# A change to a kernel

A Trainium2 kernel in raw Bass. Each change is traced through the code before it is run; then its result is given, and at the end why.

## The inputs

From the reference program:

~~~python
D_MODEL = 1024
BATCH = 1
SEQ = 256
DEPTH = 2
D_POOL = D_MODEL // 2
POOL_WINDOWS = (2, 4, 8, 16)
N_POOL_GROUPS = len(POOL_WINDOWS)
POOL_GROUP = D_POOL // N_POOL_GROUPS
D_ATTN = D_MODEL // 2
HEAD_DIM = 64
N_HEADS = D_ATTN // HEAD_DIM
DILATED_PATTERNS = ((128, 1), (512, 4), (2048, 16))
Q_BLOCK = 128
D_IN = D_POOL + 3 * D_ATTN
D_FF = 2816
N_EXPERTS = 8
TOP_K = 2
D_FF_EXPERT = 3584
EPS = 1e-6
N_DENSE = (DEPTH + 1) // 2
N_MOE = DEPTH // 2
D_MIX = D_MODEL
N_HEADS_A = 4
N_HEADS_B = 4
N_HEADS_C = D_MIX // HEAD_DIM - N_HEADS_A - N_HEADS_B
ROPE_DIM = HEAD_DIM // 4
ROPE_THETA = 500000.0
MOBA_BLOCK = 256
MOBA_TOPK = 3
DSA_TOPK = 256
IDX_HEADS = 8
IDX_DIM = 64
N_MOD = 9
RMS_EPS = 1e-6
NEG = -1e30
D_IN_2 = sum(SPLIT_SIZES)
_drawn_inputs = setup_inputs
def setup_inputs(seed=0):
    out = dict(first_inputs(seed))
    for name, value in second_inputs(seed + 1).items():
        if name != "x":
            out[name + "_2"] = value
    return out
def setup_inputs(seed=0):
    import zlib
    import numpy as np
    out = dict(_drawn_inputs(seed))
    spreads = {}
    factors = {'b_ada_2': 2.671, 'norm_g_2': 2.771, 'qk_g_2': 8.0, 'out_g_2': 4.263}
    for name, (base, spread) in spreads.items():
        noise = np.random.default_rng([zlib.crc32(name.encode()), seed]).standard_normal(out[name].shape)
        drawn = base * np.exp(spread * noise) if base else spread * noise
        out[name] = __import__('jax').numpy.asarray(drawn.astype(out[name].dtype))
    for name, factor in factors.items():
        out[name] = (out[name] * factor).astype(out[name].dtype)
    return out
~~~

## The kernel

This version passes the check below. Parts that the changes do not touch are left out, as marked.

~~~python
from contextlib import ExitStack
import concourse.bass as bass
import numpy as np
from concourse import mybir
P = 128
T = 256
D = 1024
KB = D // P
TT = T // P
D_FF = 2816
D_FFX = 3584
NE = 8
IDX = 8
NS = 4
TILE = 3072
# ... lines 16 to 43 left out
STREAM = [IN1, OUTP, FF, IN1, OUTP, NE * FX] + [FF, IN2, OUTP, FF] * 2
STARTS = [sum(STREAM[:i]) for i in range(len(STREAM) + 1)]
N_TILES = STARTS[-1]
IN_STAGE = (0, 3, 7, 11)
FFN_STAGE = (2, 5, 6, 9, 10, 13)
MOE_STAGE = 5
HEADS = {0: 0, 1: 2, 2: 3, 5: 6, 6: 7, 7: 9, 8: 10, 9: 11, 10: 13}
HEAD_AT = {n: i for i, n in enumerate(HEADS)}
SECOND_AT = {n: i for i, n in enumerate(n for n in HEADS if HEADS[n] in FFN_STAGE)}
# ... lines 53 to 55 left out
NORM_AFTER = {0: 2, 2: 6, 3: 8, 4: 9}
SPLITS = [STARTS[i] - (STREAM[MOE_STAGE] if i > MOE_STAGE else 0) for i in range(len(STREAM) + 1)]
# ... lines 58 to 76 left out
def build(nc, x_in, wstream, astream, crow, wpool, wrouter, vectors, consts, out):
# ... lines 78 to 83 left out
    with ctx:
# ... lines 85 to 89 left out
        w_hi, w_lo = w_parts[:, 0], w_parts[:, 1]
        ring = sb("ring", [P, NS, TILE])
# ... lines 92 to 122 left out
        ada_w = proj[:, 0:ADA_SLOTS * D // T, :].rearrange("p k t -> p (k t)").rearrange(
            "p (s n) -> p s n", s=ADA_SLOTS)
        silu_row = vtok[:, 0, 0:D]
        htok = vtok[:, :, 0:D]
        up_hi, up_lo = w_hi[:, :, 0:2 * D], w_lo[:, :, 0:2 * D]
        he_hi, he_lo = (w[:, :, 2 * D:3 * D].rearrange("p b (k c) -> p b k c", k=KB) for w in (w_hi, w_lo))
# ... lines 129 to 175 left out
        second_hi = sem("second_hi")
        second_lo = sem("second_lo")
# ... lines 178 to 277 left out
        def moe_tile(n):
            return (STARTS[MOE_STAGE] + n) % NS, 16 * ((STARTS[MOE_STAGE] + n) // NS + 1)
# ... lines 280 to 303 left out
        def unit_tile(m, u):
            i, _, _, last = UNITS[m // 2][u]
            return SPLITS[IN_STAGE[m]] + i, last
# ... lines 307 to 322 left out
        def head_part(n, half):
            if HEADS[n] in FFN_STAGE:
                return slice(half * D, (half + 1) * D)
# ... lines 326 to 329 left out
        def head_half(n, k):
            if HEADS[n] not in FFN_STAGE and n:
# ... lines 332 to 335 left out
        for stage in Y_STAGE:
            if stage == MOE_STAGE:
                continue
            for k in range(KB):
                last = k == KB - 1 or (stage not in FFN_STAGE and k % FB == FB - 1)
                done += not last
                Y_COUNT[stage, k] = (last, SPLITS[stage + 1] if stage in FFN_STAGE
                                     else SPLITS[stage] + k // FB + 1) if last else (last, done)
        block = ctx.enter_context(nc.Block())
        @block.sync
        def _(sp):
            def load(s, i):
                sp.dma_start(ring[:, s, :], wstream[i]).then_inc(tile_in[s], 16)
# ... lines 349 to 357 left out
            with nc.sync.Fori(1, rounds) as r:
                for s in range(NS):
                    sp.wait_ge(tile_used, r * NS + (s - NS + 1))
                    sp.dma_start(ring[:, s, :], wstream[bass.ds(r * NS + s, 1), :, :]
# ... lines 362 to 370 left out
        def _(pool):
# ... lines 372 to 396 left out
            def windows(m):
                pool.wait_ge(in_copied, UNITS_BEFORE[m] + 4)
                if m == 0:
                    pool.wait_ge(consts_loaded, 16 * 3)
                src = upad
                for i, step in enumerate((1, 2, 4, 8)):
                    dst = win[i % 2]
                    after(pool, "pool", nc.gpsimd.tensor_tensor(
                        dst[:, i:4, 16:16 + T], src[:, i:4, 16:16 + T],
                        src[:, i:4, 16 - step:16 - step + T], ALU.add))
                    after(pool, "pool", nc.gpsimd.tensor_scalar(
                        sq[:, i, 16:T], dst[:, i, 32:16 + T], 0.5 / step, None, ALU.mult))
                    after(pool, "pool", nc.gpsimd.tensor_tensor(
                        sq[:, i, 0:16], dst[:, i, 16:32], C("invcnt")[:, i * 16:(i + 1) * 16], ALU.mult))
                    src = dst
                nc.gpsimd.tensor_tensor(sq[:, 0:4, :], sq[:, 0:4, :], upad[:, :, 16:16 + T],
                                        ALU.subtract).then_inc(d_ready, 1)
            def ropes(m):
                n = len(PAIRS) * (m - 2)
                for i, (b, w) in enumerate(PAIRS):
                    pool.wait_ge(rot_ready, n + i + 1)
                    nc.gpsimd.tensor_tensor(proj[:, b:b + w, :], proj[:, b:b + w, :],
                                            C("cos").unsqueeze(1).broadcast_to([P, w, T]), ALU.mult)\
                        .then_inc(cos_ready, 1)
            def sticks(m):
                n = 8 * (m - 2)
                for h in range(10):
                    if h < 8:
                        pool.wait_ge(sp_ready, n + h + 1)
                        nc.gpsimd.tensor_tensor(st_d[:, h % 2, 2, :], st_d[:, h % 2, 0, :],
                                                C("strict"), ALU.mult).then_inc(spm_ready, 1)
                    if h > 1:
                        g = h - 2
                        pool.wait_ge(a_exp, n + g + 1)
                        nc.gpsimd.tensor_tensor(st_d[:, g % 2, 3, :], st_d[:, g % 2, 3, :],
                                                C("strict"), ALU.mult).then_inc(a_ready, 1)
            norm(0)
            windows(0)
            pool.wait_ge(as_ready, KB * (SPLIT_INPUTS.index("c0") + 1))
            row()
            ada_first(0)
            norm(1)
            ada_rest(0)
            norm(2)
            windows(1)
            norm(3)
            norm(5)
            pool.wait_ge(x_ready, KB * 4)
            row()
            ada_first(1)
            ada_rest(1)
            norm(6)
            ropes(2)
            sticks(2)
            pool.wait_ge(as_ready, KB * (SPLIT_INPUTS.index("c2") + 1))
            row()
            ada_first(2)
            norm(7)
            ada_rest(2)
            ada_first(3)
            norm(8)
            ada_rest(3)
            norm(9)
            ropes(3)
            sticks(3)
            norm(10)
        @block.scalar
        def _(act):
            act.wait_ge(x_loaded, 16 * 2)
            act.wait_ge(const_set, 4)
            def head(n, half, unused=True):
                stage, at = HEADS[n], head_part(n, half)
                q = SPLITS[stage]
                act.wait_ge(tile_in[STARTS[stage] % NS], 16 * (STARTS[stage] // NS + 1))
                if q >= 2 and unused:
                    act.wait_ge(split_used, q - 1)
                nc.scalar.activation(w_hi[:, q % 2, at], ring[:, STARTS[stage] % NS, at], ACT.Copy)\
                    .then_inc(head_hi, 1)
            def norm(n):
                early = n in NORM_AFTER.values()
                if n in HEADS and n and not early:
                    head(n, 0)
                    head(n, 1)
# ... lines 480 to 485 stand in the diff
                                         scale=both[:, KB + k:KB + k + 1] if n == 5 else D ** -0.5)\
# ... lines 487 to 493 stand in the diff
                                     bias=both[:, 3 * KB:3 * KB + 1] if n == 5 else V("eps")).then_inc(std_ready, 1)
                if n == 3:
                    act.wait_ge(both_squares, 1)
                    nc.scalar.activation(both[:, KB:2 * KB], both[:, 0:KB], ACT.Sqrt).then_inc(both_roots, 1)
                if n == 5:
                    final_squares(0)
                if n in HEADS:
                    if n == 0:
                        head(n, 0)
                        head(n, 1)
                    act.sem_inc(hi_ready, 1 if HEADS[n] in FFN_STAGE else 2)
                if n < 3:
                    split_input(f"n{n}", hT, h_ready, KB * n)
                elif n >= 5:
                    for k in range(KB):
                        act.wait_ge(normed, KB * (n - 5) + k + 1)
                        if k == 0:
                            act.wait_ge(mod_done, MOD_BATCH[n])
                        shift = mod[:, (n - 5) // 3, 3 * ((n - 5) % 3) * KB + k:
                                    3 * ((n - 5) % 3) * KB + k + 1]
                        nc.scalar.activation(a_hi[:, k, :], sq[:, k, :], ACT.Identity, bias=shift)\
                            .then_inc(ah_ready, 1)
                    if n == 5:
                        final_squares(4)
                if n in HEADS:
                    stage = HEADS[n]
                    if stage in FFN_STAGE:
                        second(n, 1).then_inc(hi_ready, 1)
                    else:
                        hi_tile(stage, 1)
            def final_squares(k0):
                for k in range(k0, k0 + 4):
                    nc.scalar.activation(hT[:, k, :], xT[:, k, :], ACT.Square).then_inc(final_sq, 1)
            def second(n, half):
                stage, at = HEADS[n], slice(half * D, (half + 1) * D)
                r, q = (STARTS[stage] + 1) % NS, (SPLITS[stage] + 1) % 2
                act.wait_ge(split_used, SPLITS[stage])
                act.wait_ge(tile_in[r], 16 * ((STARTS[stage] + 1) // NS + 1))
                return nc.scalar.activation(w_hi[:, q, at], ring[:, r, at], ACT.Copy)
            def split_input(name, src, ready, before):
                for k in range(KB):
                    act.wait_ge(ready, before + k + 1)
                    nc.scalar.activation(a_hi[:, k, :], src[:, k, :], ACT.Copy).then_inc(ah_ready, 1)
            def hi(stage, i, a, b):
                act.wait_ge(tile_in[(STARTS[stage] + i) % NS], 16 * ((STARTS[stage] + i) // NS + 1))
                q = SPLITS[stage] + i
                nc.scalar.activation(w_hi[:, q % 2, a:b], ring[:, (STARTS[stage] + i) % NS, a:b], ACT.Copy)\
                    .then_inc(hi_ready, 1)
            def hi_tile(stage, i):
                if i < STREAM[stage]:
                    for h in range(2):
                        hi_half(stage, i, h)
            def hi_half(stage, i, h):
                q = SPLITS[stage] + i
                if q >= 2:
                    act.wait_ge(split_used, q - 1)
                hi(stage, i, h * TILE // 2, (h + 1) * TILE // 2)
            def hi_outproj(stage):
                for i in range(2, OUTP):
                    hi_tile(stage, i)
            def in_copies(m, first=0, end=None):
                if m < 2 and not first:
                    nc.scalar.preload_act_table_set("natural_log_exp_and_others")
                stage = IN_STAGE[m]
                for n, (i, kind, at, last) in list(enumerate(UNITS[m // 2]))[first:end]:
                    bank = unit_bank(m, n)
                    wait_unit(act, m, n)
                    if kind == "v":
                        cols, (v, tt) = IN_COLS[m // 2], at
                        a, b = sum(cols[:v]), sum(cols[:v + 1])
                        nc.scalar.activation(vtok[:, tt, a:b], ps[:, bank, 0:b - a], ACT.Copy)\
                            .then_inc(in_copied, 1)
                    else:
                        if m < 2 and at < 4:
                            dst, scale = upad[:, at, 16:16 + T], 1.0
                        else:
                            isq = (4 <= at < 8) if m < 2 else (13 <= at < 17)
                            dst, scale = proj[:, at, :], (HD ** -0.5 if isq else 1.0)
                        nc.scalar.activation(dst, ps[:, bank, 0:T], ACT.Copy, scale=scale).then_inc(in_copied, 1)
                    if last:
# ... lines 574 to 719 left out
            def ffn(f, n):
                base, stage = chunks_before(f), FFN_STAGE[f]
                q0, i0 = SPLITS[stage], STARTS[stage]
                def chunk(c, r=0, last=False):
                    s, nx = (i0 + c) % NS, (i0 + c + 1) % NS
                    rt_ = 16 // NS
                    if c and not last:
                        act.wait_ge(gu_ready, r + (base + c))
                        act.wait_ge(tile_in[nx], r * rt_ + 16 * ((i0 + c + 1) // NS + 1))
                        nc.scalar.activation(w_hi[:, (q0 + c + 1) % 2, 0:UP], ring[:, nx, 0:UP], ACT.Copy)\
                            .then_inc(hi_ready, 1)
                    if last and f in NORM_AFTER:
                        act.wait_ge(gu_ready, base + c)
                        for half in range(2 if HEADS[NORM_AFTER[f]] in FFN_STAGE else 1):
# ... lines 734 to 736 left out
                    nc.scalar.activation(w_hi[:, (q0 + c) % 2, UP:TILE], ring[:, s, UP:TILE], ACT.Copy)\
# ... lines 738 to 749 left out
                for c in range(lead, n - 1):
                    chunk(c)
                    if f == 2 and c == FINAL_AT:
                        act.wait_ge(final_ss, 1)
                        nc.scalar.activation(norm_s[:, 0, :], SS[:, T:2 * T], ACT.Sqrt, scale=1.0 / D, bias=V("eps"))\
                            .then_inc(final_std, 1)
                chunk(n - 1, last=True)
            def up_hi_half(n, r, half):
                s, n_in = moe_tile(n)
                act.wait_ge(tile_in[s], r * (16 * FX // NS) + n_in)
                nc.scalar.activation(up_hi[:, n % 2, half * D:(half + 1) * D], ring[:, s, half * D:(half + 1) * D],
                                     ACT.Copy).then_inc(xup_hi, 1)
            def down_hi(n, r):
                s, n_in = moe_tile(n)
                act.wait_ge(tile_in[s], r * (16 * FX // NS) + n_in)
                nc.scalar.activation(wd_hi[:, n % 2, :], ring[:, s, UP:TILE], ACT.Copy).then_inc(xdown_hi, 1)
            def moe_first():
                act.wait_ge(split_used, SPLITS[MOE_STAGE])
# ... lines 768 to 781 left out
                nc.scalar.activation(he_hi[:, n_e % 2, 4 * half:4 * half + 4, :],
                                     ps[:, bank, :].rearrange("p (k c) -> p k c", k=4), ACT.Copy)\
                    .then_inc(xg_hi, 1)
            def moe_fast():
                def expert(n_e, r, last=False):
                    for c in range(FX):
                        n = n_e * FX + c
                        act.wait_ge(xup_done, r * FX + (n + 1))
                        act.wait_ge(xmul_ready, r * FX + (n + 1))
                        nc.scalar.activation(sg[:, n % 2, 0:P], ps[:, 4 + n % 2, 0:P], ACT.Silu)\
                            .then_inc(xsilu_ready, 1)
                        if not (last and c >= FX - 2):
                            up_hi_half(n + 2, r, 0)
                        if not (last and c == FX - 1):
                            act.wait_ge(xdown_done, r * FX + (n + 2))
                            down_hi(n + 1, r)
                        act.wait_ge(xturn_ready, r * FX + (n + 3))
                        nc.scalar.activation(hid_hi[:, n % 2, 0:CAP], ps[:, 6, 0:CAP], ACT.Copy)\
                            .then_inc(xhid_hi, 1)
                        if not (last and c >= FX - 2):
                            up_hi_half(n + 2, r, 1)
                        if n_e and c < 2:
                            act.wait_ge(xdown_done, r * FX + (n_e * FX + 2))
                            nc.scalar.activation(ye[:, c * 512:(c + 1) * 512],
                                                 ps[:, 2 * ((n_e - 1) % 2) + c, :], ACT.Copy).then_inc(ye_ready, 1)
                        for half in range(2):
                            if not last and c == GATHER[half] + 1:
                                tokens(n_e + 1, r, half, 7)
                        if n_e == 0 and c - 1 in TURN:
                            i = TURN.index(c - 1)
                            act.wait_ge(gp_ready, i + 1)
                            nc.scalar.activation(scatter[:, 2 * i:2 * i + 2, :],
                                                 ps[:, 7, :].rearrange("p (e t) -> p e t", e=2),
                                                 ACT.Copy).then_inc(gp_copied, 1)
                expert(0, 0)
                for n_e in range(1, NE - 1):
                    expert(n_e, 0)
                expert(NE - 1, 0, last=True)
                act.wait_ge(xdown_done, NE * FX + 2)
                for c in range(2):
                    nc.scalar.activation(ye[:, c * 512:(c + 1) * 512], ps[:, 2 * ((NE - 1) % 2) + c, :], ACT.Copy)\
                        .then_inc(ye_ready, 1)
            def moe():
                tokens(0, 0, 0, 6)
                tokens(0, 0, 1, 7)
                act.wait_ge(wide_ready, 1)
                is_wide = nc.scalar.value_load(wide[0:1, 0:1], min_val=0, max_val=1)
                with nc.scalar.If(is_wide == 0):
                    moe_fast()
                with nc.scalar.Else():
                    moe_wide()
            norm(0)
            mixer1(0)
            norm(1)
            ffn(0, FF)
            norm(2)
            mixer1(1)
            norm(3)
            moe_first()
            for i in range(4):
                act.wait_ge(ht_ready, i + 1)
                nc.scalar.activation(htok[:, i // 2, (i % 2) * 512:(i % 2 + 1) * 512], ps[:, 4 + i % 2, :],
                                     ACT.Copy).then_inc(ht_copied, 1)
            act.wait_ge(route_exp_in, 1)
            nc.scalar.activation(rt[:, 8, :, 0:1], rt[:, 7, :, 0:1], ACT.Exp).then_inc(route_exp, 1)
            moe()
            for l in range(2):
                norm(5 + 3 * l)
                ffn(2 + 2 * l, FF)
                norm(6 + 3 * l)
                mixer2(2 + l)
                norm(7 + 3 * l)
                ffn(3 + 2 * l, FF)
        @block.vector
        def _(dve):
            dve.wait_ge(x_loaded, 16 * 2)
            dve.wait_ge(const_set, 4)
            def head(n, half):
                at = head_part(n, half)
                r, q = STARTS[HEADS[n]] % NS, SPLITS[HEADS[n]] % 2
# ... lines 862 to 867 stand in the diff
                    e = SPLIT_INPUTS.index(f"n{n}")
                elif n < 3:
                    e = SPLIT_INPUTS.index(f"n{n}")
                if n == 5:
                    head(n, 0)
# ... lines 873 to 884 stand in the diff
                    head(0, 0)
                def scaled(k):
                    if n < 4:
                        g = V("norm_ffn" if n % 2 else "norm_mix", (n // 2) * KB + k)
                        nc.vector.scalar_tensor_tensor(hT[:, k, :], xT[:, k, :], g, norm_s[:, 1, :],
                                                       ALU.mult, ALU.mult).then_inc(h_ready, 1)
                    else:
                        by = both[:, 2 * KB + k:2 * KB + k + 1] if n == 5 else gs[:, n - 5, k:k + 1]
                        nc.vector.scalar_tensor_tensor(sq[:, k, :], xT[:, k, :], by, norm_s[:, 1, :],
                                                       ALU.mult, ALU.mult).then_inc(normed, 1)
                def rest(k):
                    dve.wait_ge(ah_ready, KB * e + k + 1)
                    if n >= 5:
                        dve.wait_ge(normed, KB * (n - 5) + k + 1)
                        at = s_at(k)
                        nc.vector.scalar_tensor_tensor(
                            a_lo[:, k, :], sq[:, k, :], mod[:, (n - 5) // 3, at:at + 1], a_hi[:, k, :],
                            ALU.add, ALU.subtract).then_inc(as_ready, 1)
                    else:
                        dve.wait_ge(h_ready, KB * n + k + 1)
                        nc.vector.tensor_tensor(a_lo[:, k, :], hT[:, k, :], a_hi[:, k, :],
                                                ALU.subtract).then_inc(as_ready, 1)
                if n == 3:
                    for k in range(KB):
                        scaled(k)
                else:
                    scaled(0)
                    for k in range(1, KB):
                        scaled(k)
                        rest(k - 1)
                        if n == 0 and k == 4:
                            head(0, 1)
                    rest(KB - 1)
                if n in HEADS:
                    stage = HEADS[n]
                    dve.wait_ge(head_lo, 2 * HEAD_AT[n] + 2)
                    if stage in FFN_STAGE:
                        dve.sem_inc(split_ready, 1)
                        lo(stage, 1, D, UP, 2 * SPLITS[stage] + 1, False)
                    else:
                        dve.sem_inc(split_ready, 2)
                        dve.sem_inc(tile_used, 1)
                        lo_tiles(stage, [1])
            def lo(stage, i, a, b, n, free):
                dve.wait_ge(hi_ready, n + 1)
                q = (SPLITS[stage] + i) % 2
                nc.vector.tensor_tensor(w_lo[:, q, a:b], ring[:, (STARTS[stage] + i) % NS, a:b],
                                        w_hi[:, q, a:b], ALU.subtract).then_inc(split_ready, 1)
                if free:
                    dve.wait_ge(split_ready, n + 1)
                    dve.sem_inc(tile_used, 1)
            def lo_tiles(stage, tiles):
                for i in tiles:
                    for h in range(2):
                        lo(stage, i, h * TILE // 2, (h + 1) * TILE // 2, 2 * (SPLITS[stage] + i) + h, h == 1)
            def residual(r, gate=None, early=None):
                for k in range(KB):
# ... lines 942 to 947 stand in the diff
                        ins = nc.vector.tensor_tensor(xT[:, k, :], xT[:, k, :], Y[:, k, :], ALU.add)
                    else:
                        ins = nc.vector.scalar_tensor_tensor(xT[:, k, :], Y[:, k, :],
                                                             hg[:, gate, k:k + 1], xT[:, k, :],
                                                             ALU.mult, ALU.add)
                    ins.then_inc(x_ready, 1)
            def softmax_units(m, masks, meanwhile=None):
                for i in range(5):
                    if i < 4:
                        u, nk, buf = 4 * m + i, P * (i % 2 + 1), sm2[i % 2]
                        s_ps = ps[:, 0:2, :].rearrange("p b (h t) -> p (b h) t", h=2)[:, :, 0:nk]
                        dve.wait_ge(s_ready, u + 1)
                        if u >= 2:
                            dve.wait_ge(pt_ready, u - 1)
                        nc.vector.tensor_tensor(buf[:, :, 0:nk], s_ps,
                                                masks[i].unsqueeze(1).broadcast_to([P, 4, nk]), ALU.add)\
                            .then_inc(s_used, 1)
                        dve.wait_ge(s_used, u + 1)
                        at = 16 * (u % 2)
                        nc.vector.tensor_reduce(small[:, at:at + 4], buf[:, :, 0:nk], AX, ALU.max, negate=True)\
                            .then_inc(max_ready, 1)
                    if i > 0:
                        u = 4 * m + i - 1
                        at = 16 * (u % 2)
                        dve.wait_ge(exp_ready, 4 * (u + 1))
                        after(dve, "dve", nc.vector.reciprocal(small[:, at + 8:at + 12], small[:, at + 4:at + 8]))
                        nk, buf = P * ((i - 1) % 2 + 1), sm2[(i - 1) % 2]
                        nc.vector.tensor_tensor(
                            buf[:, :, 0:nk], buf[:, :, 0:nk],
                            small[:, at + 8:at + 12].unsqueeze(2).broadcast_to([P, 4, nk]), ALU.mult)\
                            .then_inc(p_ready, 1)
                        if meanwhile and i < 4:
                            meanwhile(i - 1)
            def head_roots(rooted, n):
                dve.wait_ge(rooted, n)
                nc.vector.reciprocal(norm_s[0:16, 1, :], norm_s[0:16, 0, :]).then_inc(root_ready, 1)
            def cat_norm(m):
                first = CAT_FIRST[m // 2]
                e = SPLIT_INPUTS.index(f"c{m}")
                def root(g):
                    dve.wait_ge(cstd_ready, 2 * m + g + 1)
                    if m < 2:
                        after(dve, "dve", nc.vector.reciprocal(proj[:, 14 + g, :], proj[:, 14 + g, :]))
                    else:
                        nc.vector.reciprocal(sq[0:16, g, :], sq[0:16, g, :]).then_inc(root_ready, 1)
                def scaled(p):
                    k = CAT_ORDER[m // 2][p]
                    if m < 2:
                        g, by = V("cat_g", m * KB + k), proj[:, 14 + k // 4, :]
                    else:
                        g = V("out_g", (m - 2) * KB + k)
                        by = ps[:, (0, 1, 7, 6)[p // 2], (k % 2) * T:(k % 2 + 1) * T]
                        dve.wait_ge(spread_ready, KB * (m - 2) + KB // 2 + p // 2 + 1)
                    nc.vector.scalar_tensor_tensor(cat[:, k, :], cat[:, k, :], g, by,
                                                   ALU.mult, ALU.mult).then_inc(cat_ready, 1)
                def rest(p):
                    k = CAT_ORDER[m // 2][p]
                    dve.wait_ge(ah_ready, KB * e + p + 1)
                    dve.wait_ge(cat_ready, KB * m + p + 1)
                    nc.vector.tensor_tensor(a_lo[:, k, :], cat[:, k, :], a_hi[:, k, :],
                                            ALU.subtract).then_inc(as_ready, 1)
                root(0)
                for p in range(first):
                    scaled(p)
                if m < 2:
                    lo_outproj(m, 1, 0)
                for p in range(first):
                    rest(p)
                root(1)
                scaled(first)
                for p in range(first + 1, KB):
                    scaled(p)
                    rest(p - 1)
                rest(KB - 1)
                if m < 2:
                    lo_outproj(m, 1, 1)
                lo_tiles(IN_STAGE[m] + 1, range(2, OUTP))
            def lo_outproj(m, j, h):
                stage = IN_STAGE[m] + 1
                lo(stage, j, h * TILE // 2, (h + 1) * TILE // 2, 2 * (SPLITS[stage] + j) + h, h == 1)
# ... lines 1028 to 1033 left out
            def mixer2(m):
# ... lines 1035 to 1104 left out
                def softplus(h):
# ... lines 1106 to 1113 left out
                    nc.vector.tensor_tensor(st_d[:, n % 2, 1, :], st_d[:, n % 2, 0, :], z,
                                            ALU.subtract).then_inc(sp_ready, 1)
# ... lines 1116 to 1140 left out
            def ffn(f, n):
                base, stage = chunks_before(f), FFN_STAGE[f]
                q0, i0 = SPLITS[stage], STARTS[stage]
# ... lines 1144 to 1148 left out
                def chunk(c, r=0, last=False, blocks=()):
                    b = c % 2
                    if c and not last:
                        n_part = 2 * q0 + up_part(c + 1)
                        dve.wait_ge(hi_ready, r * 2 + (n_part + 1))
                        nc.vector.tensor_tensor(w_lo[:, (q0 + c + 1) % 2, 0:UP],
                                                ring[:, (i0 + c + 1) % NS, 0:UP],
                                                w_hi[:, (q0 + c + 1) % 2, 0:UP], ALU.subtract)\
                            .then_inc(split_ready, 1)
                    if last and f in NORM_AFTER:
                        for half in range(2 if HEADS[NORM_AFTER[f]] in FFN_STAGE else 1):
# ... lines 1160 to 1162 left out
                    nc.vector.tensor_tensor(w_lo[:, (q0 + c) % 2, UP:TILE], ring[:, (i0 + c) % NS, UP:TILE],
                                            w_hi[:, (q0 + c) % 2, UP:TILE], ALU.subtract)\
# ... lines 1165 to 1177 left out
                    nc.vector.tensor_tensor(hid_lo[:, b, :], hid[:, b, :], hid_hi[:, b, :], ALU.subtract)\
# ... lines 1179 to 1196 left out
            def both_norms():
                g = V("final", 0, KB)
                after(dve, "dve", nc.vector.tensor_tensor(both[:, 0:KB], g, g, ALU.mult))
                nc.vector.tensor_scalar(both[:, 0:KB], both[:, 0:KB], EPS, 1.0 / D, ALU.add, ALU.mult)\
# ... lines 1201 to 1211 left out
            def up_lo_half(n, r, half):
                s, _ = moe_tile(n)
                dve.wait_ge(xup_hi, r * (2 * FX) + (2 * n + half + 1))
                at = slice(half * D, (half + 1) * D)
                nc.vector.tensor_tensor(up_lo[:, n % 2, at], ring[:, s, at], up_hi[:, n % 2, at],
                                        ALU.subtract).then_inc(xup_lo, 1)
            def down_lo(n, r, signal):
                s, _ = moe_tile(n)
                dve.wait_ge(xdown_hi, r * FX + (n + 1))
                nc.vector.tensor_tensor(wd_lo[:, n % 2, :], ring[:, s, UP:TILE], wd_hi[:, n % 2, :],
                                        ALU.subtract).then_inc(signal, 1)
# ... lines 1223 to 1227 left out
            def moe_wide():
                dve.sem_inc(hid_wide, 2)
                dve.sem_inc(y_added, 1)
                with nc.vector.Fori(0, NE) as e:
# ... lines 1232 to 1237 left out
                    with nc.vector.Fori(0, FX // NS) as r:
                        for j in range(NS):
                            c, b = e * FX + r * NS + j, j % 2
                            dve.wait_ge(sg_wide, c + 1)
                            dve.wait_ge(tile_used, c + (STARTS[MOE_STAGE] - 1))
# ... lines 1243 to 1249 left out
                    dve.wait_ge(tile_used, e * FX + (STARTS[MOE_STAGE] + FX))
# ... lines 1251 to 1258 left out
            def tokens(n_e, r, half, bank):
                dve.wait_ge(xg_hi, r * 2 + (2 * n_e + half + 1))
                at = slice(4 * half, 4 * half + 4)
                nc.vector.tensor_tensor(he_lo[:, n_e % 2, at, :],
                                        ps[:, bank, :].rearrange("p (k c) -> p k c", k=4),
                                        he_hi[:, n_e % 2, at, :], ALU.subtract).then_inc(xg_lo, 1)
            def moe_fast():
# ... lines 1266 to 1285 left out
                def expert(n_e, r, last=False):
                    for c in range(FX):
# ... lines 1288 to 1297 left out
                        nc.vector.tensor_tensor(hid_lo[:, n % 2, 0:CAP], ps[:, 6, 0:CAP], hid_hi[:, n % 2, 0:CAP],
                                                ALU.subtract).then_inc(xhid_lo, 1)
# ... lines 1300 to 1331 left out
            def router():
# ... lines 1333 to 1356 left out
                nc.vector.tensor_tensor(d, m2, m1, ALU.subtract).then_inc(route_exp_in, 1)
# ... lines 1358 to 1397 left out
            residual(0, early=1)
# ... lines 1399 to 1409 left out
            for l in range(2):
# ... lines 1411 to 1417 left out
                residual(5 + 3 * l, 3 * l + 1, early=7 + 3 * l)
# ... lines 1419 to 1422 left out
        def _(pe):
# ... lines 1424 to 1430 left out
            def parts(stage, i, a, b):
                q = (SPLITS[stage] + i) % 2
                return w_hi[:, q, a:b], w_lo[:, q, a:b]
            def wait_half(stage, i, k):
                if k % (KB // 2) == 0:
                    pe.wait_ge(split_ready, 2 * (SPLITS[stage] + i) + k // (KB // 2) + 1)
            def wait_input(name, k):
                pe.wait_ge(as_ready, KB * SPLIT_INPUTS.index(name) + k + 1)
            def norm(n):
# ... lines 1440 to 1446 left out
                if n in HEADS:
# ... lines 1448 to 1556 left out
            def outproj(m):
                stage = IN_STAGE[m] + 1
                if m >= 2:
                    pe.wait_ge(cat_ready, KB * m + CAT_FIRST[1])
                    pe.wait_ge(split_ready, 2 * SPLITS[stage] + 2)
# ... lines 1562 to 1742 left out
            def ffn(f, n, norm_n):
                base, stage = chunks_before(f), FFN_STAGE[f]
                q0 = SPLITS[stage]
                def up(c, r=0):
# ... lines 1747 to 1750 left out
                    for k, g in [(k, g) for k in range(KB) for g in range(2)] if c < 2 else \
# ... lines 1752 to 1754 left out
                        if c == 1 and (k, g) == (0, 0):
                            pe.wait_ge(second_lo, SECOND_AT[norm_n] + 1)
# ... lines 1757 to 1811 left out
            def moe_wide():
                t0 = STARTS[MOE_STAGE]
                def up(j, c, n_in):
                    s, b = (t0 + j) % NS, j % 2
                    pe.wait_ge(tile_in[s], n_in)
                    w = ring[:, s, 0:UP].rearrange("p (k g f) -> p k g f", k=KB, g=2)
# ... lines 1818 to 1823 left out
                def down(j, c, first=False):
                    s, b = (t0 + j) % NS, j % 2
                    pe.wait_ge(hid_wide, c + 3)
                    w = ring[:, s, UP:].rearrange("p (d f) -> p d f", d=KB)
# ... lines 1828 to 1858 left out
            def moe_fast():
# ... lines 1860 to 1877 left out
                def down(n, r):
                    b, c, bank = n % 2, n % FX, 2 * (n // FX % 2)
                    pe.wait_ge(xhid_lo, r * FX + (n + 3))
                    pe.wait_ge(tile_used, r * FX + (STARTS[MOE_STAGE] + n + 1))
                    for i, (h, w) in enumerate(((hid_hi, wd_hi), (hid_hi, wd_lo), (hid_lo, wd_hi))):
                        for half in range(2):
                            ins = mm(ps[:, bank + half, :], h[:, b, 0:CAP], w[:, b, half * D // 2:(half + 1) * D // 2],
# ... lines 1885 to 1972 left out
def _ffn_tiles(wg, wu, wd):
    n = wg.shape[1] // P
    gu = np.stack([w.reshape(KB, P, n, P).transpose(2, 1, 0, 3) for w in (wg, wu)], axis=3)
    return np.concatenate([gu.reshape(n, P, 2 * D), wd.reshape(n, P, D)], axis=2)
# ... lines 1977 to 2023 left out
def kernel(**inputs):
# ... lines 2025 to 2053 left out
    astream = np.concatenate([a["w_ada_2"][l].T.reshape(MODB, P, D) for l in range(2)])
# ... lines 2055 to 2059 left out
    host = {
# ... lines 2061 to 2063 left out
        "crow": np.broadcast_to(a["c_2"].reshape(1, D), (P, D)),
# ... lines 2065 to 2077 left out
    return y.transpose(1, 0, 2).reshape(1, D, T).transpose(0, 2, 1)
~~~

## The check

Each version is built for the chip and then run in the instruction-level simulator with its race detector on. The run must end, and the outputs must be finite and agree with the reference within bounds. A version can fail by a data race, a semaphore race, a deadlock, NaN or inf, wrong values, a read of memory that it has not written, or a refusal by the build. The simulator fills memory that was never written with NaN and refuses most reads of bytes that still belong to an earlier tile. The race detector takes semaphore waits and drains, with what follows from them, as order. Queue order serves between TensorE's matmuls and transposes, except in the row-tile case below; on another engine it does not order a compute instruction's write after an earlier compute instruction's read, whatever the distance. It also counts as data races, when nothing orders them, two engines on one PSUM bank and 32-partition quadrant, reads included; two matmuls from different row tiles of one tiling mode into one bank and quadrant; and two Pool instructions in which different Q7 cores both read or both write the same 16 partitions, the cores being counted from each operand's start partition. A wait on an engine's compute instruction covers its earlier compute instructions. Most reads of SBUF or PSUM bytes last written under another tensor's name are refused, padding included.

## Change 1, to the kernel above

~~~diff
--- before.py
+++ after.py
@@ -480,6 +480,8 @@
                 if n == 5:
                     act.wait_ge(both_roots, 1)
                 for k in range(KB):
+                    if k == 6 and n in SECOND_AT and n != 5:
+                        second(n, 0).then_inc(second_hi, 1)
                     if n:
                         act.wait_ge(x_ready, KB * (n - 1 - (n == 5)) + k + 1)
                     nc.scalar.activation(sq[:, k, :], xT[:, k, :], ACT.Square,
@@ -487,7 +489,7 @@
                         .then_inc(sq_ready, 1)
                 if early and HEADS[n] not in FFN_STAGE:
                     head(n, 1)
-                if n in SECOND_AT:
+                if n == 5:
                     second(n, 0).then_inc(second_hi, 1)
                 act.wait_ge(ss_ready, norm_at(n) + 1)
                 nc.scalar.activation(norm_s[:, 0, :], SS[:, 0:T], ACT.Sqrt,
@@ -862,6 +864,12 @@
                 dve.wait_ge(head_hi, 2 * HEAD_AT[n] + half + 1)
                 nc.vector.tensor_tensor(w_lo[:, q, at], ring[:, r, at], w_hi[:, q, at], ALU.subtract)\
                     .then_inc(head_lo, 1)
+            def second_rest(n):
+                stage = HEADS[n]
+                dve.wait_ge(second_hi, SECOND_AT[n] + 1)
+                q = (SPLITS[stage] + 1) % 2
+                nc.vector.tensor_tensor(w_lo[:, q, 0:D], ring[:, (STARTS[stage] + 1) % NS, 0:D],
+                                        w_hi[:, q, 0:D], ALU.subtract).then_inc(second_lo, 1)
             def norm(n):
                 if n >= 5:
                     s_at = lambda k: 3 * ((n - 5) % 3) * KB + k
@@ -873,12 +881,8 @@
                     head(n, 1)
                 if n in (2, 6, 9):
                     head(n, 1)
-                if n in SECOND_AT:
-                    stage = HEADS[n]
-                    dve.wait_ge(second_hi, SECOND_AT[n] + 1)
-                    q = (SPLITS[stage] + 1) % 2
-                    nc.vector.tensor_tensor(w_lo[:, q, 0:D], ring[:, (STARTS[stage] + 1) % NS, 0:D],
-                                            w_hi[:, q, 0:D], ALU.subtract).then_inc(second_lo, 1)
+                if n == 5:
+                    second_rest(n)
                 dve.wait_ge(std_ready, norm_at(n) + 1)
                 after(dve, "dve", nc.vector.reciprocal(norm_s[:, 1, :], norm_s[:, 0, :]))
                 if n == 0:
@@ -942,6 +946,8 @@
                     if early and k == 6:
                         head(early, 0)
                         head(early, 1)
+                        if early in SECOND_AT:
+                            second_rest(early)
                     last, count = Y_COUNT[Y_STAGE[r], k | 1]
                     dve.wait_ge(split_used if last else y_done, count)
                     if gate is None:
~~~

### Trace

1. The diff, hunk by hunk.
 - ACT `norm`, inside the k loop: at `k == 6`, for n in SECOND_AT except 5, `second(n, 0).then_inc(second_hi, 1)` goes before the `x_ready` wait. It reads `ring` and writes `w_hi`.
 - ACT `norm`, after the loop: the old `second(n, 0)` now runs only for `n == 5`.
 - DVE: new helper `second_rest(n)`. It waits on `second_hi`, reads `ring` and `w_hi`, writes `w_lo[:, q, 0:D]` and increments `second_lo`.
 - DVE `norm`: the block for every n in SECOND_AT becomes a call for `n == 5` only.
 - DVE `residual`: at `k == 6` with `early` set, `second_rest(early)` follows the two `head` calls when `early in SECOND_AT`.

2. The set of norms. `HEADS = {0: 0, 1: 2, 2: 3, 5: 6, 6: 7, 7: 9, 8: 10, 9: 11, 10: 13}` and `FFN_STAGE = (2, 5, 6, 9, 10, 13)`. The norms whose stage is an FFN stage are 1, 5, 7, 8 and 10, so SECOND_AT = {1: 0, 5: 1, 7: 2, 8: 3, 10: 4}. Five increments of `second_hi` and five of `second_lo` belong to a full run.

3. ACT increments of `second_hi`. The new in-loop call runs for n = 1, 7, 8, 10, and the post-loop call for n = 5. Program order is 1, 5, 7, 8, 10, giving values 1 to 5. The count is unchanged.

4. First trip, n = 1. Could ACT and DVE wait on each other? ACT at k = 6 has passed `act.wait_ge(x_ready, KB * (n - 1 - (n == 5)) + k + 1)` for k = 0..5, so it needs `x_ready` of 6. DVE in `residual(0, early=1)` has issued those six incrementing adds before its own k = 6. DVE then waits `head_hi`; for n = 1, which is not early in the NORM_AFTER sense, ACT issues both heads at the top of `norm`. It next waits `second_hi >= 1`, which ACT gives at k = 6 without needing a seventh `x_ready`. No cycle arises between the two.

5. ACT's `second` also holds `act.wait_ge(split_used, SPLITS[stage])`. Does the PE need DVE's residual for that? For k = 6 the residual itself reads `Y_COUNT[Y_STAGE[r], 7]`. For an output projection k = 7 is `last`, with count `SPLITS[stage] + 7 // FB + 1`. FB is in lines left out; if it is TILE // D = 3 this equals SPLITS of the next stage, the very value `second` waits for. Those tiles' low parts are issued before the residual on DVE (`lo_tiles(IN_STAGE[m] + 1, range(2, OUTP))`). The earlier placement therefore asks for nothing that depends on k = 6 or 7 of the residual.

6. Slot reuse of `w_lo[:, (SPLITS[stage] + 1) % 2, 0:D]`. For the norms other than 5, its previous occupant is split tile SPLITS[stage] - 1. `split_used >= SPLITS[stage]` is passed by ACT before the copy, and DVE waits for that copy's `second_hi`. The PE's reads therefore precede the DVE write through the ACT semaphore. The write of `w_hi` is guarded by the same wait. The ring bytes are guarded by `act.wait_ge(tile_in[r], ...)`, which DVE inherits; `tile_used` for that tile comes later, in the FFN chunk code. These accesses are closed. All operands are SBUF tensors, legal for both engines.

7. Which norms get a `second_rest`? The call sites after the diff are two: `if n == 5: second_rest(n)`, and `if early in SECOND_AT: second_rest(early)`. Printed `early` arguments are `residual(0, early=1)` and `residual(5 + 3 * l, 3 * l + 1, early=7 + 3 * l)`, i.e. 7 and 10. With n = 5 these make 1, 5, 7, 10. Norm 8 is missing among the printed calls.

8. Could an unprinted residual, the one after `ffn(3)`, pass `early=8`? In such a call `head(early, 0)` and `head(early, 1)` run unconditionally. But the heads of norm 8 belong to the end of FFN 3: `NORM_AFTER = {0: 2, 2: 6, 3: 8, 4: 9}`, and both ACT and DVE hold `if last and f in NORM_AFTER:` with `for half in range(2 if HEADS[NORM_AFTER[f]] in FFN_STAGE else 1)`. Of the values 2, 6, 8, 9 only 8 has a stage in FFN_STAGE (10), so the value 2 exists exactly for norm 8's two halves. The loop bodies are left out, but DVE `norm` fits: it adds `head(n, 1)` for `(2, 6, 9)` and not for 8. A second pair of heads would put `head_lo` two ahead of the counts `2 * HEAD_AT[n] + 2`. The diff changes no residual call either. So norm 8 goes through a residual without `early`, and its low part was made only by the removed block.

9. Removed block, n = 8: it held `dve.wait_ge(second_hi, 4)`, the write of `w_lo[:, (SPLITS[10] + 1) % 2, 0:D]`, and the fourth `second_lo` increment. Nothing replaces them. DVE goes on to `std_ready` and, at the end of `norm`, to `lo(stage, 1, D, UP, ...)`, which covers columns D to UP only.

10. Who waits? In PE `ffn(f, n, norm_n)`: `if c == 1 and (k, g) == (0, 0): pe.wait_ge(second_lo, SECOND_AT[norm_n] + 1)`. For FFN 2, norm 5: needs 2, has 2 (norms 1, 5). For FFN 3, norm 7: needs 3, has 3. For FFN 4, stage 10, norm 8: needs 4, has 3. The next increment is `second_rest(10)` in `residual(8, 4, early=10)`.

11. Can DVE reach that call while the PE stands still? DVE must first pass `ffn(4)`, which subtracts against `hid_hi` of every chunk, then the residual of FFN 4, which waits on PE-side `y_done` or `split_used`, then norm 9 and the whole mixer. All need PE results of FFN 4 beyond chunk 1's up projection. The PE waits for DVE's fourth `second_lo`, and DVE waits for the PE. The cycle is closed on every schedule.

12. The remaining place, n = 10: it would wait `second_hi >= 5` and is placed like n = 7. It is never reached.

13. Weighing: the moved work for norms 1, 7 and 10 is ordered by `split_used`, `tile_in` and `second_hi`, and no race was found there. The fault is the lost low half for norm 8, which leaves `second_lo` at 3 when the PE demands 4. The `second_lo` wait stands before the PE could read the stale half, so wrong values are not met first. The forecast is a deadlock in FFN 4. What stays uncertain is the unprinted residual call after FFN 3 and the `norm_n` argument of the FFN 4 call.

Verdict before the run: it deadlocks (chance of passing: 5 in 100).

### Result

The version deadlocked.

~~~text
DeadlockException: Deadlock detected!
simulate(): machine quiescent with 40 timeline(s) still parked — deadlock:
  core 0 I-10692: parked on SemWait { wait: SyncWait { sync_type: semaphore, id: 139, ant_name: Some("sg_ready"), wait_mode: sem_ge_imm, wait_value: Some(68), wait_reg: None }, receive_overhead_ns: 11 }
  core 0 I-28941: parked on SemWait { wait: SyncWait { sync_type: semaphore, id: 130, ant_name: Some("second_lo"), wait_mode: sem_ge_imm, wait_value: Some(4), wait_reg: None }, receive_overhead_ns: 29 }
~~~

## Trying a fix

Steps 7 to 11 found this fault. In the shortened message, `second_lo` awaits 4, norm 8's count; `sg_ready` awaits 68, likely chunk 1 of FFN 4 after 66 earlier chunks. The narrowed `if n == 5:` in DVE `norm` must admit 8, whose residual likely has no `early`.

~~~diff
--- before.py
+++ after.py
@@ -882,5 +882,5 @@
                 if n in (2, 6, 9):
                     head(n, 1)
-                if n == 5:
+                if n in (5, 8):
                     second_rest(n)
                 dve.wait_ge(std_ready, norm_at(n) + 1)
~~~

Norm 8 again writes its low half and gives the fourth `second_lo`, so norm 10 gives the fifth and each count matches. ACT raises `second_hi` to 4 inside its k loop, without needing this DVE work, and its `split_used` wait still orders the earlier PE reads before the write. The remaining risk is norm 10, not reached so far; it is placed like norm 7, which ran through. Chance of passing: 94 in 100.

The patched version passed the check.

The patched version passed, so norm 8's missing `second_lo` is confirmed and the fifth, norm 10's, arrives too; it was not run on a chip. The patch cures the fault and adds no excess order. Norm 8's low half stays in `norm`, outside the residual, while its ScalarE copy keeps the early place. The try guessed, marked likely, at the `sg_ready` wait's place and at a residual without `early`; neither line is printed.

## Why change 1 failed

The deciding rule comes from the code: a wait is met only if enough increments can run before it. Before the change, one block under `if n in SECOND_AT:` in Vector `norm` served all five norms, each ahead of its own FFN. A chip would hang too, since the Trainium skill's page on debugging hangs names an unsatisfiable set of semaphore waits as a cause.

The trace in hindsight. The forecast was right, and steps 7 to 11 decided it. Step 8 rested on left-out lines, the residual call after FFN 3 and the head loops' bodies, and step 10 on the unprinted `norm_n` argument. The runs bear out the conclusion drawn from them, without showing those lines. Step 5 guessed FB as 3 from `TILE // D`; the patched version keeps the early placement for 1, 7 and 10, and norm 8's ScalarE copy at `k == 6`, so these placements hold in the simulator.

To carry over. When one call site that served every member of a set is split into several special cases, list the members that each new site reaches and compare the number of increments with the waiter's count. Here `early` reached 1, 7 and 10, the other site reached 5, and 8 fell between them.
